# A change to a kernel

A Trainium2 kernel in raw Bass. Each change is traced through the code before it is run; then its result is given, and at the end why.

## The inputs

From the reference program:

~~~python
D_MODEL = 1024
BATCH = 1
SEQ = 512
DEPTH = 1
D_MIX = D_MODEL
ATTN_HEAD_DIM = 64
ATTN_HEADS = (D_MIX // 2) // ATTN_HEAD_DIM
ATTN_KV_HEADS = 2
ATTN_WIDTH = ATTN_HEADS * ATTN_HEAD_DIM
ATTN_KV_WIDTH = ATTN_KV_HEADS * ATTN_HEAD_DIM
WINDOW = 128
BLOCK = 128
ROPE_THETA = 10000.0
GLA_HEADS = 4
GLA_WIDTH = D_MIX - ATTN_WIDTH
GLA_DV = GLA_WIDTH // GLA_HEADS
GLA_DK = GLA_DV // 2
GLA_QK_WIDTH = GLA_HEADS * GLA_DK
GLA_GATE_RANK = 16
GLA_GATE_TAU = 16.0
GLA_CHUNK = 64
D_FF = 2816
PLE_DIM = 256
EPS = 1e-6
IN_SIZES = (ATTN_WIDTH, ATTN_KV_WIDTH, ATTN_KV_WIDTH,
            GLA_QK_WIDTH, GLA_QK_WIDTH, GLA_WIDTH, GLA_GATE_RANK, GLA_WIDTH)
D_IN = sum(IN_SIZES)
DEPTH_2 = 2
MEM_LEN = 256
BLOCK_Q = 128
CONV_W = 3
CONV_CH = D_MODEL // 2
DIFF_HEADS = 4
DIFF_HEAD_DIM = 64
DIFF_V_DIM = 2 * DIFF_HEAD_DIM
DIFF_QK = DIFF_HEADS * 2 * DIFF_HEAD_DIM
DIFF_WIDTH = DIFF_HEADS * DIFF_V_DIM
EVEN_IN = 3 * CONV_CH + 2 * DIFF_QK + DIFF_WIDTH
SB_HEADS = 16
def setup_inputs(seed=0):
    out = dict(first_inputs(seed))
    for name, value in second_inputs(seed + 1).items():
        if name != "x":
            out[name + "_2"] = value
    return out
def setup_inputs(seed=0):
    import zlib
    import numpy as np
    out = dict(_drawn_inputs(seed))
    spreads = {}
    factors = {'q_norm': 8.0,
     'k_norm': 7.386,
     'attn_sinks': 8.0,
     'ple_gate_norm': 4.704,
     'norm_xattn_2': 8.0,
     'norm_mem_2': 8.0,
     'norm_ffn_2': 3.997,
     'even_q_gain_2': 7.149,
     'even_k_gain_2': 7.4,
     'even_subln_2': 6.174,
     'x_q_gain_2': 8.0,
     'x_k_gain_2': 8.0}
    for name, (base, spread) in spreads.items():
        noise = np.random.default_rng([zlib.crc32(name.encode()), seed]).standard_normal(out[name].shape)
        drawn = base * np.exp(spread * noise) if base else spread * noise
        out[name] = __import__('jax').numpy.asarray(drawn.astype(out[name].dtype))
    for name, factor in factors.items():
        out[name] = (out[name] * factor).astype(out[name].dtype)
    return out
~~~

## The kernel

This version passes the check below. Parts that the changes do not touch are left out, as marked.

~~~python
from contextlib import ExitStack
import concourse.bass as bass
import numpy as np
from concourse import mybir
P = 128
SEQ = 512
D = 1024
KT = D // P
DFF = 2816
FT = DFF // P
EPS = 1e-6
NEG = -1e30
TILES = 16
SLAB = TILES * P
NB = SEQ // P
MEM = 256
# ... lines 17 to 21 left out
GROUPS = [8, 8, 6]
DOWN = KT // 2
MLP_SLABS = sum(GROUPS) + DOWN * len(GROUPS)
# ... lines 25 to 27 left out
EVEN_FIRST = 6
ODD_SLABS = 12
CROSS_SLABS = 12
# ... lines 31 to 38 stand in the diff
AT_CROSS1 = AT_ODD + ODD_SLABS + DOWN
AT_CONV1 = AT_CROSS1 + CROSS_SLABS + DOWN
SLABS = AT_CONV1 + MLP_SLABS
# ... lines 42 to 48 left out
CROSS_ITEMS = [(h, half) for h in range(4) for half in range(2)]
# ... lines 50 to 54 left out
CROSS_BESIDE = [("keys", 1), ("values", 1), ("keys", 2), ("keys", 3), ("half", 2), ("half", 2), ("half", 3), ("half", 3)]
CROSS_SUMS = {1: (1, False), 3: (2, True), 4: (3, False)}
CROSS_ENDS = {0: 6, 1: 7, 2: 8, 3: 9, 5: 10, 7: 11}
# ... lines 58 to 65 stand in the diff
    for c, n in enumerate(steps):
        for q in range(4):
            at.setdefault(i + q * n // 4, []).append(4 * c + q)
# ... lines 69 to 79 left out
    at, out = 0, {}
# ... lines 81 to 93 left out
    def done(self, sem):
        k = sem.name
        self.n[k] = self.n.get(k, 0) + 1
        self.eng.wait_ge(sem, self.i * self.per.get(k, 0) + self.n[k])
# ... lines 98 to 105 left out
def build(nc, wstream, gains, conv_w, lam_in, base, rope, later, gla_masks, alibi, gate_up,
          x_in, p_in, mem_in, out):
    ctx = ExitStack()
    with ctx:
        def sb(name, shape, dt=FP32, scope=ctx):
            return scope.enter_context(nc.sbuf_tensor(name, shape, dt))
        def sem(name):
            return ctx.enter_context(nc.semaphore(name))
# ... lines 114 to 118 left out
        op_hi = sb("op_hi", [P, KT, SEQ], FP32R)
        op_lo = sb("op_lo", [P, KT, SEQ], FP32R)
        x = sb("x", [P, KT, SEQ])
        w_raw = sb("w_raw", [P, 2, SLAB])
        w_hi = sb("w_hi", [P, 4, SLAB], FP32R)
        w_lo = sb("w_lo", [P, 4, SLAB], FP32R)
# ... lines 125 to 129 left out
        rs = sb("rs", [P, 2, SEQ])
        rs_x = sb("rs_x", [P, SEQ])
# ... lines 132 to 136 left out
        tmp = sb("tmp", [P, SEQ])
        def gcol(name, k=0, n=1):
            return g_sb[:, GAIN[name] + k:GAIN[name] + k + n]
        with ExitStack() as s:
# ... lines 141 to 150 stand in the diff
            m1_gq = sb("m1_gq", [P, 2, SEQ], FP32, s)
            m1_gk = sb("m1_gk", [P, 2, SEQ], FP32, s)
# ... lines 153 to 158 left out
            with ExitStack() as t:
# ... lines 160 to 166 left out
            with ExitStack() as t:
                gl_mask = sb("gl_mask", [P, (MASKED - 1) * P // 4], FP32, t)
                gl_state = sb("gl_state", [P, NB - 1, 2, P], FP32, t)
                gl_q = sb("gl_q", [P, 2, SEQ], FP32, t)
# ... lines 171 to 179 stand in the diff
            ev_k = sb("ev_k", [P, 4, SEQ], FP32, s)
            ev_v = sb("ev_v", [P, NB, SEQ], FP32, s)
# ... lines 182 to 186 left out
        with ExitStack() as s:
# ... lines 188 to 203 left out
        ps = ctx.enter_context(nc.psum_tensor("ps", [P, 8, SEQ], FP32))
# ... lines 205 to 208 left out
        half_done = sem("half_done")
# ... lines 210 to 212 left out
        slab_done = sem("slab_done")
        acc_free = sem("acc_free")
# ... lines 215 to 217 left out
        op_used = sem("op_used")
        op_hi_ready = sem("op_hi_ready")
        op_ready = sem("op_ready")
# ... lines 221 to 225 left out
        xsq_ready = sem("xsq_ready")
        xsq_used = sem("xsq_used")
        sums_summed = sem("sums_summed")
        rs_x_ready = sem("rs_x_ready")
        tile_ready = sem("tile_ready")
# ... lines 231 to 235 left out
        v_step = sem("v_step")
# ... lines 237 to 262 left out
        gl_u_ready = sem("gl_u_ready")
        gl_s_ready = sem("gl_s_ready")
# ... lines 265 to 270 stand in the diff
        lam_sums = sem("lam_sums")
        lam_exps = sem("lam_exps")
# ... lines 273 to 287 left out
        def pair_of(c):
            if AT_MIX1 + MIX1_FIRST <= c < AT_MIX1 + MIX1_FIRST + 2:
                return 0
            if AT_MIX1 + MIX1_SLABS <= c < AT_MIX1 + MIX1_SLABS + DOWN:
                return [5, 0, 2, 5][c - AT_MIX1 - MIX1_SLABS]
            if AT_EVEN + EVEN_FIRST <= c < AT_EVEN + EVEN_SLABS:
                return 2
            return 2 * (c % 2)
        def acc(c, j):
            return ps[:, pair_of(c) + j, :]
# ... lines 298 to 309 left out
            return ps[:, 4 + 2 * bp:6 + 2 * bp, :].rearrange("p c (a n) -> p (c a) n", n=P)
        def k_to_end():
# ... lines 312 to 317 stand in the diff
        @block.sync
        def _(sp):
# ... lines 320 to 339 left out
            for d in range(DOWN - 1):
                sp.wait_ge(acc_free, SLABS - DOWN + d + 3)
# ... lines 342 to 352 left out
        def _(pe):
            n = {"op": 0, "h": 0, "sq": 0, "job": 0, "rot": 0, "it": 0, "xsq": 0, "norm": 0, "pair": 0}
            mm_ = nc.tensor.matmul
            def start_slab(c, off=0):
                pe.wait_ge(w_ready, off + (c + 1))
                same = pair_of(c) == pair_of(c - 1)
                pe.wait_ge(acc_free, off + (c + (2 if same else 1)))
            def to_features(c, off=0, hi=op_hi, lo=op_lo, kt=KT, cols=SEQ, wait=None, last=False,
                            meanwhile=0, pieces=False):
                if not pieces:
                    start_slab(c, off)
                for k in range(kt):
                    if pieces and k % 2 == 0:
                        if k < KT - 2:
                            pe.wait_ge(piece_ready, (PIECES - 1) * c + k // 2 + 1)
                        else:
                            start_slab(c)
                    if meanwhile and 1 <= k <= meanwhile:
                        sum_squares(1)
                    if wait is not None:
                        pe.wait_ge(wait[0], wait[1] + (k + 1))
                    for j in range(2):
                        o, w = acc(c, j)[:, 0:cols], slice((j * kt + k) * P, (j * kt + k + 1) * P)
                        mm_(o, w_hi[:, c % 4, w], hi[:, k, 0:cols], start=(k == 0), stop=False)
                        mm_(o, w_hi[:, c % 4, w], lo[:, k, 0:cols], start=False, stop=False)
                        mm = mm_(o, w_lo[:, c % 4, w], hi[:, k, 0:cols], start=False, stop=(k == kt - 1))
                    if last and k < kt - 1:
                        mm.then_inc(op_used, 1)
                mm.then_inc(slab_done, 1)
# ... lines 382 to 403 left out
            def sum_rows(cols=SEQ, columns=True):
                n["xsq"] += KT
                pe.wait_ge(xsq_used, n["xsq"])
                if n["norm"]:
                    pe.wait_ge(rs_x_ready, n["norm"])
                if n["job"]:
                    pe.wait_ge(rs_ready, n["job"])
                mm = mm_(ps[:, SS, 0:cols], ones, sums[:, 0:cols], start=True, stop=True)
                if columns:
                    for b in range(cols // P):
                        mm = mm_(ps[:, 5, b:b + 1], sums[:, b * P:(b + 1) * P], ones[:, 0:1],
                                 start=True, stop=True)
                mm.then_inc(sums_summed, 1)
                n["norm"] += 1
            def sum_pair():
# ... lines 419 to 421 left out
                pe.wait_ge(sq_added, n["pair"])
                mm_(ps[:, JOB_BANKS[n["job"] % 2], :], ones, sq[:, n["sq"] % 2, :], start=True, stop=True
# ... lines 424 to 447 stand in the diff
                sum_rows(columns=False)
                with pe.Fori(0, 2) as i:
                    for f in range(1, 8):
                        up(at + f, 12 * i)
                    down(at + 8, 8, 12 * i, 8 * i + n["h"])
# ... lines 453 to 459 stand in the diff
                for d in range(DOWN):
                    to_features(at + d, wait=(op_ready, n["op"]) if d == 0 else None, last=(d == DOWN - 1),
                                meanwhile=heads if d == 0 else 0)
                n["op"] += KT
            def quarter_features(c, q):
# ... lines 465 to 472 left out
                if q == 3:
                    mm.then_inc(slab_done, 1)
            def eighth_features(c, e):
# ... lines 476 to 483 left out
                if e == 7:
                    mm.then_inc(slab_done, 1)
# ... lines 486 to 562 left out
            def slide_scores(i, t, b):
                lo = max(b - 1, 0) * P
# ... lines 565 to 653 left out
            def half_features(c, upper):
                for k in range(KT // 2 * upper, KT // 2 * (upper + 1)):
                    if not upper and c == AT_MIX1 + MIX1_SLABS:
                        if k:
                            sum_squares(1)
                        pe.wait_ge(op_ready, n["op"] + k + 1)
                    if upper:
                        pe.wait_ge(op_ready, n["op"] + k + 1)
# ... lines 662 to 666 left out
                if upper:
                    mm.then_inc(slab_done, 1)
# ... lines 669 to 673 left out
            pe.wait_ge(op_ready, n["op"] + 6)
            half_features(c + 1, 0)
            half_features(c, 1)
            half_features(c + 1, 1)
# ... lines 678 to 701 stand in the diff
                to_features(c + d, wait=(op_ready, n["op"]) if d == 0 else None)
                if d == 0:
                    sum_rows()
# ... lines 705 to 718 left out
            def diff_out(it, h, b):
                if b == 0 and h >= 1:
                    pe.wait_ge(tile_ready, TILES_DIFF + h)
# ... lines 722 to 731 left out
            def cross(at, layer):
# ... lines 733 to 788 left out
                for i in range(N + 2):
                    if i < N:
                        h, half = CROSS_ITEMS[i]
# ... lines 792 to 818 left out
                    if i >= 2:
                        h, half = CROSS_ITEMS[i - 2]
# ... lines 821 to 897 left out
        def _(act):
# ... lines 899 to 901 left out
            f_ = nc.scalar.activation
            def high(c, off=0, half=0):
                if c >= SLABS:
                    return
                act.wait_ge(w_landed[c % 2], 16 * half + 16 * (c // 2))
                if c >= 4:
                    act.wait_ge(slab_done, off + (c - 3))
                elif c == 3:
                    act.wait_ge(slab_done, off + 1)
                f_(w_hi[:, c % 4, :], w_raw[:, c % 2, :], ACT.Copy).then_inc(w_hi_ready, 1)
            def logs_and_exps():
                nc.scalar.preload_act_table_set("natural_log_exp_and_others")
            def load(name, dst, src):
                act.dma_start(dst, src).then_inc(aux[name], 16)
            def square(src):
                if n["sq"] >= 2:
                    act.wait_ge(sq_summed, n["sq"] - 1)
                f_(sq[:, n["sq"] % 2, 0:src.shape[1]], src, ACT.Square).then_inc(sq_ready, 1)
                n["sq"] += 1
            def square_made(src, slab=None):
                if slab is not None:
                    act.wait_ge(acc_free, slab + 3)
                else:
                    n["tile"] += 1
                    act.wait_ge(tile_ready, n["tile"])
                square(src)
            def inverse_rms(size, cols=SEQ, tiles=1, bank=None):
# ... lines 929 to 932 left out
                bank = JOB_BANKS[n["job"] % 2] if bank is None else bank
                o = rs[:, n["job"] % 2, 0:cols]
                f_(o, ps[:, bank, 0:cols], ACT.Ln, bias=gcol("eps"), scale=1.0 / size).then_inc(a_step, 1)
                done(a_step)
                f_(o, o, ACT.Exp, scale=-0.5).then_inc(rs_ready, 1)
                n["job"] += 1
            def square_sum(src):
                if n["xsq"] >= 2:
# ... lines 941 to 947 stand in the diff
                    if at:
                        act.wait_ge(acc_free, at - DOWN + k // 2 + 3)
                    else:
                        act.wait_ge(x_landed[k // 2], 16)
                for k in range(KT - 4):
                    updated(k)
                    if early:
                        high_part(k)
# ... lines 956 to 961 stand in the diff
                        act.wait_ge(op_used, n["used"])
                    if k >= KT - 4:
                        updated(k)
                    if k >= KT - 4 or not early:
                        high_part(k)
                    if k >= KT - 4:
                        square_sum(x[:, k, :])
                if not early:
                    n["used"] += 1
                if update is not None:
                    update()
                for k in range(KT - 2, KT):
                    updated(k)
                    high_part(k)
                for k in range(KT - 2, KT):
                    square_sum(x[:, k, :])
            def inverse_rms_x(row=rs_x, columns=rs_col[:, 0:NB]):
                n["norm"] += 1
                act.wait_ge(sums_summed, n["norm"])
                pairs = [(row[:], ps[:, SS, 0:row.shape[1]])]
                if columns is not None:
                    pairs.append((columns, ps[:, 5, 0:columns.shape[1]]))
                for dst, src in pairs:
                    f_(dst, src, ACT.Ln, bias=gcol("eps"), scale=1.0 / D).then_inc(a_step, 1)
                    done(a_step)
# ... lines 987 to 993 stand in the diff
                def finish_up(c, f, i):
                    if conv:
                        act.wait_ge(scaled_ready, 8 * i + (n["h"] + f + 1))
                        act.wait_ge(h_ready, 8 * i + (n["h"] + f))
                        for j in range(2):
                            if j:
                                act.wait_ge(acc_free, 12 * i + (c + 3))
                            tap = cw[:, bass.ds(8 * i + f, 1), j, 2:3].rearrange("p a b -> p (a b)")
                            f_(conv_buf[:, j, :], u_buf[:, j, :], ACT.Copy, scale=tap).then_inc(tap_ready, 1)
                        act.wait_ge(conv_ready, 8 * i + (n["conv"] + f + 1))
                        f_(sil[:, c % 2, :], conv_buf[:, 0, :], ACT.Silu).then_inc(sil_ready, 1)
                    else:
                        act.wait_ge(scaled_ready, 8 * i + (n["h"] + f + 1))
                        f_(sil[:, c % 2, :], sil[:, c % 2, :], ACT.Silu).then_inc(sil_ready, 1)
                def down(c, i, slabs=DOWN):
                    for d in range(slabs):
                        high(c + d + 3, 12 * i, 6 * i)
                high(at + 3)
                inverse_rms_x(columns=None)
                finish_up(at, 0, 0)
                with act.Fori(0, 2) as i:
                    for f in range(1, 8):
                        up(at + f, f, i)
                    down(at + 8, i)
# ... lines 1018 to 1027 stand in the diff
                for j in range(2):
                    o = s[:, it % ring, j, 0:width]
                    ins = f_(o, scores_of(it, j, width), ACT.Exp, bias=stat[:, st + 2 + j:st + 3 + j], scale=0.125,
                             accum_out=stat[:, st + 4 + j:st + 5 + j])
                    if sinks is not None:
                        ins = f_(stat[:, st + 6 + j:st + 7 + j], gcol("sinks", sinks + j), ACT.Exp,
                                 bias=stat[:, st + 2 + j:st + 3 + j])
                ins.then_inc(e_ready, 1)
            def copy_turned(it, pt, width, banks):
# ... lines 1037 to 1110 left out
            def to_end():
                act.wait_ge(gl_e_ready, 1)
                for t in range(2):
                    for b in range(NB):
                        at = slice(b * P, (b + 1) * P)
                        ins = f_(m1_la[:, t, at], m1_b[:, t, at], ACT.Exp, scale=-1.0,
# ... lines 1117 to 1126 left out
            for t in range(2):
                f_(sq[:, t, 0:(NB - 1) * P], ps[:, 4 + t, 0:(NB - 1) * P], ACT.Copy).then_inc(gl_kn_ready, 1)
            def gl_cornered(l):
                half = 1 << (l - 1)
                for bp in range(2):
# ... lines 1132 to 1134 left out
                    for j in range(0, P, 2 * half):
                        ins = f_(gl_a[j:j + half, bp, :, j + half:j + 2 * half],
                                 gl_raw(bp)[j:j + half, :, j + half:j + 2 * half], ACT.Copy)
                    ins.then_inc(gl_c_ready, 1)
# ... lines 1139 to 1146 left out
            f_(m1_gog[:], m1_gog[:], ACT.Silu).then_inc(silu_ready, 1)
            logs_and_exps()
            high(AT_MIX1 + MIX1_FIRST + 3 + 3)
# ... lines 1150 to 1154 left out
                inverse_rms(P)
            for d in range(DOWN - 1):
# ... lines 1157 to 1183 stand in the diff
            c = AT_EVEN
            high(c + 3)
            inverse_rms_x()
            act.wait_ge(aux["bias"], 16)
            for h in range(4):
                ins = f_(ev_bias[:, h, :], ev_s[:, h // 2, h % 2, :], ACT.Copy)
            ins.then_inc(bias_ready, 1)
            for d in range(1, 5):
                high(c + d + 3)
# ... lines 1193 to 1198 left out
            f_(stat[:, 32:34], stat[:, 32:34], ACT.Exp).then_inc(lam_exps, 1)
# ... lines 1200 to 1211 left out
            def cross(at, layer):
# ... lines 1213 to 1237 left out
                for i in range(N + 1):
                    if i < N:
# ... lines 1240 to 1242 left out
                        for j in range(2):
                            ins = f_(cr_s[:, it % 2, j, :], ps[:, 4 + i % 2, j * MEM:(j + 1) * MEM], ACT.Exp,
# ... lines 1245 to 1306 left out
        def _(dve):
# ... lines 1308 to 1320 left out
            def apply(dst, src, gain, cols=SEQ, last=True):
                dve.wait_ge(rs_ready, n["job"] + 1)
                ins = v.scalar_tensor_tensor(dst, src, gain, rs[:, n["job"] % 2, 0:cols], ALU.mult, ALU.mult)
                if last:
                    ins.then_inc(rs_used, 1)
                    done(rs_used)
                    n["job"] += 1
                else:
                    ins.then_inc(v_step, 1)
                    done(v_step)
            def low_part(name, k):
# ... lines 1332 to 1334 left out
                v.scalar_tensor_tensor(op_lo[:, k, :], x[:, k, :], gcol(name, k), op_hi[:, k, :].bitcast(FP32),
                                       ALU.mult, ALU.subtract).then_inc(op_ready, 1)
                done(op_ready)
            def add_squares(k, cols=SEQ):
                src = sq[:, n["xsq"] % 2, 0:cols]
                n["xsq"] += 1
                dve.wait_ge(xsq_ready, n["xsq"])
                if k == 0:
                    if n["sums"]:
                        dve.wait_ge(sums_summed, n["sums"])
                    n["sums"] += 1
                    v.tensor_copy(sums[:, 0:cols], src).then_inc(xsq_used, 1)
# ... lines 1347 to 1357 stand in the diff
                for k in range(KT - 4, KT - 2):
                    low_part(name, k)
                    add_squares(k)
                update()
                for k in range(KT - 2, KT):
                    low_part(name, k)
                for k in range(KT - 2, KT):
                    add_squares(k)
            def use_rs_x():
                n["norm"] += 1
                dve.wait_ge(rs_x_ready, n["norm"])
# ... lines 1369 to 1373 left out
            def onto_x(c, d, off=0, half=1.0):
                dve.wait_ge(slab_done, off + (c + 1))
                for j in range(2):
                    ins = v.scalar_tensor_tensor(x[:, 2 * d + j, :], acc(c, j), half, x[:, 2 * d + j, :],
                                                 ALU.mult, ALU.add)
                    if j:
                        ins.then_inc(acc_free, 1)
                        done(acc_free)
                    else:
                        ins.then_inc(v_step, 1)
                        done(v_step)
            def keep(c, dsts, scale=None):
                dve.wait_ge(slab_done, c + 1)
                for j, dst in enumerate(dsts):
                    rows = dst.shape[0]
                    if scale is None:
                        ins = v.tensor_tensor(dst, acc(c, j)[0:rows, :], rs_x[0:rows, :], ALU.mult)
                    else:
                        ins = v.scalar_tensor_tensor(dst, acc(c, j), scale, rs_x[:], ALU.mult, ALU.mult)
                    if j == len(dsts) - 1:
                        ins.then_inc(acc_free, 1)
                        done(acc_free)
                    else:
                        ins.then_inc(v_step, 1)
                        done(v_step)
            def keep_rows(c, dst, cols=256):
                dve.wait_ge(slab_done, c + 1)
                v.tensor_tensor(dst, acc_rows(c)[:, :, 0:cols], rs_rows(NB, cols), ALU.mult).then_inc(acc_free, 1)
                done(acc_free)
            def low(c, off=0):
                if c >= SLABS:
                    return
# ... lines 1406 to 1420 stand in the diff
                        if j:
                            dve.wait_ge(slab_done, SLABS)
                        else:
                            dve.wait_ge(half_done, 1)
                        v.scalar_tensor_tensor(x[:, k, :], acc(SLABS - 1, j), scale, x[:, k, :], ALU.mult, ALU.add
# ... lines 1426 to 1432 stand in the diff
                        v.tensor_tensor(u_buf[:, 0, :], acc(c, 0), rs_x[:], ALU.mult).then_inc(scaled_ready, 1)
                        done(scaled_ready)
                        v.tensor_tensor(u_buf[:, 1, :], acc(c, 1), rs_x[:], ALU.mult).then_inc(acc_free, 1)
                        done(acc_free)
                        for j in range(2):
                            dve.wait_ge(tap_ready, 16 * i + (n["taps"] + 2 * f + j + 1))
                            buf, u = conv_buf[:, j, :], u_buf[:, j, :]
                            w1, w0 = (cw[:, bass.ds(8 * i + f, 1), j, t:t + 1].rearrange("p a b -> p (a b)")
                                      for t in (1, 0))
                            v.scalar_tensor_tensor(buf[:, 1:SEQ], u[:, 0:SEQ - 1], w1, buf[:, 1:SEQ],
                                                   ALU.mult, ALU.add).then_inc(v_step, 1)
                            done(v_step)
                            v.scalar_tensor_tensor(buf[:, 2:SEQ], u[:, 0:SEQ - 2], w0, buf[:, 2:SEQ],
                                                   ALU.mult, ALU.add).then_inc(v_step if j else conv_ready, 1)
                            done(v_step if j else conv_ready)
                        value = conv_buf[:, 1, :]
                    else:
                        v.tensor_tensor(sil[:, c % 2, :], acc(c, 0), rs_x[:], ALU.mult).then_inc(scaled_ready, 1)
                        done(scaled_ready)
                        v.tensor_tensor(tmp[:], acc(c, 1), rs_x[:], ALU.mult).then_inc(acc_free, 1)
# ... lines 1453 to 1455 left out
                    v.tensor_tensor(tmp[:], sil[:, c % 2, :], value, ALU.mult).then_inc(v_step, 1)
                    done(v_step)
                    slot = f % 8
                    v.tensor_copy(h_hi[:, slot, :], tmp[:]).then_inc(v_step, 1)
# ... lines 1460 to 1469 left out
                with dve.Fori(0, 2) as i:
                    mine.enter(i, per)
                    for f in range(1, 8):
                        up(at + f, f, i)
                        low(at + f + 3, 12 * i)
                    for d in range(DOWN):
                        onto_x(at + 8 + d, d, 12 * i, scale)
                        low(at + 8 + d + 3, 12 * i)
                    up(at + 12, 8, i)
                    low(at + 12 + 3, 12 * i)
                mine.leave(2)
                for f in range(1, GROUPS[2]):
                    up(at + 24 + f, 16 + f, 0)
# ... lines 1483 to 1489 stand in the diff
                mx, negm = stat[:, st:st + 2], stat[:, st + 2:st + 4]
                v.tensor_reduce(mx, ps[:, 4 + 2 * (it % 2):6 + 2 * (it % 2), 0:width], AX, ALU.max).then_inc(v_step, 1)
                done(v_step)
                if sinks is None:
# ... lines 1494 to 1498 left out
            def probabilities(it, s, width, sinks=False, lam=None, ring=3):
# ... lines 1500 to 1502 left out
                if sinks:
                    v.tensor_tensor(total, total, stat[:, st + 6:st + 8], ALU.add).then_inc(v_step, 1)
# ... lines 1505 to 1638 left out
            def gl_decays(l):
                half, size = 1 << (l - 1), 1 << l
# ... lines 1641 to 1656 left out
            def gl_scaled(l):
                half, size = 1 << (l - 1), 1 << l
# ... lines 1659 to 1669 left out
            def gl_masked(l):
                for bp in range(2):
                    dve.wait_ge(gl_p_ready, 2 * l + bp + 1)
                    if l == 0:
                        ins = v.tensor_tensor(gl_a[:, bp, :, :], gl_raw(bp), spread(ident, 8), ALU.mult)
                    else:
                        ins = v.copy_predicated(gl_a[:, bp, :, :], spread(level_mask(l), 8), gl_raw(bp))
                    ins.then_inc(gl_a_ready, 1)
                    done(gl_a_ready)
            def gl_states():
# ... lines 1680 to 1682 left out
                for b in range(2, NB):
                    for t in range(2):
                        ins = v.scalar_tensor_tensor(gl_state[:, b - 1, t, :], gl_state[:, b - 2, t, :],
# ... lines 1686 to 1714 left out
            for h in range(4):
                apply(tmp[:], ps[:, h, :], gcol("gla_out"))
                v.tensor_tensor(tmp[:], tmp[:], m1_gog[:, h, :], ALU.mult).then_inc(v_step, 1)
                done(v_step)
                operand(4 + h, tmp[:])
            low(c + 12)
            update_and_norm(AT_MIX1 + MIX1_SLABS, "ffn2")
# ... lines 1722 to 1771 stand in the diff
            def convolve(d):
                c = AT_EVEN + EVEN_FIRST
                dve.wait_ge(slab_done, c + d + 1)
                v.tensor_tensor(ev_c[:, 0, :], acc(c + d, 0), rs_x[:], ALU.mult).then_inc(v_step, 1)
                done(v_step)
                v.tensor_tensor(ev_c[:, 1, :], acc(c + d, 1), rs_x[:], ALU.mult).then_inc(acc_free, 1)
# ... lines 1778 to 1784 left out
                for back in (1, 2):
                    v.scalar_tensor_tensor(y[:, back:SEQ], u[:, 0:SEQ - back], tap[2 - back],
                                           y[:, back:SEQ], ALU.mult, ALU.add).then_inc(v_step, 1)
                    done(v_step)
            def out_gate(d):
                c = AT_EVEN + EVEN_FIRST
                dve.wait_ge(slab_done, c + 4 + d + 1)
                for j in range(2):
                    t = 2 * d + j
                    v.tensor_tensor(ev_y[:, t, :], ev_y[:, t, :], rs_x[:], ALU.mult).then_inc(v_step, 1)
                    done(v_step)
                    ins = v.tensor_tensor(ev_y[:, t, :], ev_y[:, t, :], acc(c + 4 + d, j), ALU.mult)
                    if j:
                        ins.then_inc(acc_free, 1)
# ... lines 1799 to 1951 left out
            def softplus(t, kb):
                i, at, w = NB * t + NB - 1 - kb, cut_at(t, kb), SEQ - kb * P
                b = Z_BANKS[i % len(Z_BANKS)]
                buf, hi = od_s[:, :, at:at + w], od_hi[:, :, at:at + w]
# ... lines 1956 to 1985 left out
def _tiles(w, columns):
    kt = w.shape[0] // P
# ... lines 1988 to 2009 left out
def _mlp(up_a, up_b, down):
    a = _tiles(up_a, [up_a[:, i:i + P] for i in range(0, DFF, P)])
    b = _tiles(up_b, [up_b[:, i:i + P] for i in range(0, DFF, P)])
    out, f = [], 0
    for size in GROUPS:
        out += [_pair(a[f + i], b[f + i]) for i in range(size)]
        rows = down[f * P:(f + size) * P]
        out += _features(rows)
        f += size
    return out
def _by_partition(v):
    return np.asarray(v).reshape(-1, P).T
def _shape_constants():
# ... lines 2023 to 2036 left out
    for l in range(1, MASKED):
        size, half = 1 << l, 1 << (l - 1)
# ... lines 2039 to 2044 left out
def lay_out(i):
    w_in = i["w_in"][0]
    aq, ak, av, gq, gk, gv, glr, gog = np.split(w_in, np.cumsum([512, 128, 128, 256, 256, 512, 16])[:7], axis=1)
    order = [h for t in range(4) for h in (t, t + 4)]
    aq = aq.reshape(D, 8, 64)[:, order].reshape(D, 512)
    w_out = i["w_out"][0]
    w_out = np.concatenate([w_out[:512].reshape(8, 64, D)[order].reshape(512, D), w_out[512:]])
    kg = _tiles(w_in, [ak, glr])
# ... lines 2053 to 2062 stand in the diff
    for t in range(4):
        slabs += _features(np.concatenate([ew[:, 512 + t * P:512 + (t + 1) * P],
                                           ew[:, 1024 + t * P:1024 + (t + 1) * P]], axis=1))
    slabs += _features(ew[:, 0:512])
    slabs += _features(i["even_w_out_2"][0])
# ... lines 2068 to 2074 left out
    def conv(l):
# ... lines 2076 to 2127 left out
~~~

## The check

Each version is built for the chip and then run in the instruction-level simulator with its race detector on. The run must end, and the outputs must be finite and agree with the reference within bounds. A version can fail by a data race, a semaphore race, a deadlock, NaN or inf, wrong values, a read of memory that it has not written, or a refusal by the build. The simulator fills memory that was never written with NaN and refuses most reads of bytes that still belong to an earlier tile.

## Change 1, to the kernel above

~~~diff
--- before.py
+++ after.py
@@ -31,8 +31,9 @@
 AT_MLP1 = 0
 AT_MIX1 = AT_MLP1 + MLP_SLABS
 AT_MLP2 = AT_MIX1 + MIX1_SLABS + DOWN
-AT_PLE = AT_MLP2 + MLP_SLABS
-AT_EVEN = AT_PLE + 1 + DOWN
+AT_EMB = AT_MLP2 + MLP_SLABS - DOWN
+AT_PLE = AT_MLP2 + MLP_SLABS + 1
+AT_EVEN = AT_PLE + DOWN
 AT_CROSS0 = AT_EVEN + EVEN_SLABS + DOWN
 AT_CONV0 = AT_CROSS0 + CROSS_SLABS + DOWN
 AT_ODD = AT_CONV0 + MLP_SLABS
@@ -58,8 +59,7 @@
 PAIRS = KT
 SOFTPLUS_LINEAR = 30.0
 Z_BANKS = [4, 6, 0]
-TILES_PLE = 0
-TILES_DIFF = TILES_PLE + KT - 1
+TILES_DIFF = 0
 LEVELS = 7
 def spread_quarters(steps):
     at, ends, i = {}, {}, 0
@@ -141,10 +141,12 @@
             h_hi = sb("h_hi", [P, 8, SEQ], FP32R, s)
             h_lo = sb("h_lo", [P, 8, SEQ], FP32R, s)
             sil = sb("sil", [P, 2, SEQ], FP32, s)
-            conv_buf = sb("conv_buf", [P, 2, SEQ], FP32, s)
-            u_buf = sb("u_buf", [P, 2, SEQ], FP32, s)
-            cw = sb("cw", [P, FT, 2, 3], FP32, s)
-            pl_p = sb("pl_p", [P, 2, SEQ], FP32, s)
+            with ExitStack() as t:
+                conv_buf = sb("conv_buf", [P, 2, SEQ], FP32, t)
+                u_buf = sb("u_buf", [P, 2, SEQ], FP32, t)
+                cw = sb("cw", [P, FT, 2, 3], FP32, t)
+                pl_p = sb("pl_p", [P, 2, SEQ], FP32, t)
+            pl_e = sb("pl_e", [P, KT, SEQ], FP32, s)
             pl_hi = sb("pl_hi", [P, 2, SEQ], FP32R, s)
             pl_lo = sb("pl_lo", [P, 2, SEQ], FP32R, s)
         with ExitStack() as s:
@@ -171,9 +173,7 @@
                 gl_k = sb("gl_k", [P, 2, SEQ], FP32, t)
                 gl_a = sb("gl_a", [P, 2, 8, P], FP32, t)
         with ExitStack() as s:
-            pl_e = sb("pl_e", [P, KT, SEQ], FP32, s)
             pl_g = sb("pl_g", [P, 2, SEQ], FP32, s)
-            rs_emb = sb("rs_emb", [P, SEQ], FP32, s)
         with ExitStack() as s:
             ev_y = sb("ev_y", [P, 4, SEQ], FP32, s)
             ev_q = sb("ev_q", [P, 4, SEQ], FP32, s)
@@ -265,6 +265,8 @@
         gl_o_ready = sem("gl_o_ready")
         p_cut = sem("p_cut")
         emb_done = sem("emb_done")
+        emb_kept = sem("emb_kept")
+        gate_half = sem("gate_half")
         gate_scaled = sem("gate_scaled")
         gated = sem("gated")
         bias_ready = sem("bias_ready")
@@ -312,6 +314,10 @@
             return m1_c[:, 0:2 * SEQ].rearrange("p (t n) -> p t n", t=2)
         def keys_bank(at):
             return 2 * (at % 2)
+        rs_emb = rs[:, 0, :]
+        def emb_bank(o):
+            b = pair_of(AT_EMB)
+            return ps[:, [b, b + 1, 5, 6, 7][o % 5], :]
         def spread(ap, n):
             return ap.unsqueeze(1).to_broadcast([ap.shape[0], n, ap.shape[1]])
         block = ctx.enter_context(nc.Block())
@@ -424,24 +430,40 @@
                     ).then_inc(sq_summed, 2)
                 n["sq"] += 2
                 n["job"] += 1
-            def by_halves(c, kt):
+            def by_halves(c, kt, half, hi=h_hi, lo=h_lo, last=False):
                 start_slab(c)
                 for j in range(2):
                     for k in range(kt):
                         o, w = acc(c, j), slice((j * kt + k) * P, (j * kt + k + 1) * P)
-                        mm_(o, w_hi[:, c % 4, w], h_hi[:, k, :], start=(k == 0), stop=False)
-                        mm_(o, w_hi[:, c % 4, w], h_lo[:, k, :], start=False, stop=False)
-                        mm = mm_(o, w_lo[:, c % 4, w], h_hi[:, k, :], start=False, stop=(k == kt - 1))
-                    mm.then_inc(slab_done if j else half_done, 1)
-            def mlp(at):
+                        mm_(o, w_hi[:, c % 4, w], hi[:, k, :], start=(k == 0), stop=False)
+                        mm_(o, w_hi[:, c % 4, w], lo[:, k, :], start=False, stop=False)
+                        mm = mm_(o, w_lo[:, c % 4, w], hi[:, k, :], start=False, stop=(k == kt - 1))
+                        if last and j and k < kt - 1:
+                            mm.then_inc(op_used, 1)
+                    mm.then_inc(slab_done if j else half, 1)
+            def embeddings(c):
+                start_slab(c)
+                pe.wait_ge(p_cut, 2)
+                for o in range(KT):
+                    if o >= 5:
+                        pe.wait_ge(emb_kept, o - 4)
+                    for k in range(2):
+                        w = slice((o * 2 + k) * P, (o * 2 + k + 1) * P)
+                        mm_(emb_bank(o), w_hi[:, c % 4, w], pl_hi[:, k, :], start=(k == 0), stop=False)
+                        mm_(emb_bank(o), w_hi[:, c % 4, w], pl_lo[:, k, :], start=False, stop=False)
+                        mm = mm_(emb_bank(o), w_lo[:, c % 4, w], pl_hi[:, k, :], start=False, stop=(k == 1))
+                    mm.then_inc(emb_done if o < KT - 1 else slab_done, 1)
+            def mlp(at, emb=False):
                 def up(c, off=0, wait=None, pieces=False):
                     to_features(c, off, wait=wait, pieces=pieces)
-                def down(c, size, off, h):
+                def down(c, size, off, h, emb=False):
                     for d in range(DOWN):
                         if c + d == SLABS - 1:
-                            by_halves(c + d, size)
+                            by_halves(c + d, size, half_done)
                         else:
                             to_features(c + d, off, h_hi, h_lo, size, wait=(h_ready, h) if d == 0 else None)
+                        if emb and d == 0:
+                            sum_rows(columns=False)
                 up(at, wait=(op_ready, n["op"]), pieces=(at == 0))
                 if at == 0:
                     pe.wait_ge(base_landed, 16)
@@ -453,7 +475,9 @@
                     up(at + 12, 12 * i)
                 for f in range(1, GROUPS[2]):
                     up(at + 24 + f)
-                down(at + 24 + GROUPS[2], GROUPS[2], 0, n["h"] + 16)
+                if emb:
+                    embeddings(AT_EMB)
+                down(at + 24 + GROUPS[2] + emb, GROUPS[2], 0, n["h"] + 16, emb)
                 n["op"] += KT
                 n["h"] += FT
             def project(at, heads=0):
@@ -678,24 +702,12 @@
             for d in range(2, DOWN):
                 to_features(c + d, last=(d == DOWN - 1))
             n["op"] += KT
-            mlp(AT_MLP2)
-            c = AT_PLE
-            start_slab(c)
-            pe.wait_ge(p_cut, 2)
-            for o in range(KT):
-                if o >= 2:
-                    pe.wait_ge(tile_ready, TILES_PLE + o - 1)
-                for k in range(2):
-                    w = slice((o * 2 + k) * P, (o * 2 + k + 1) * P)
-                    mm_(acc(c, o % 2), w_hi[:, c % 4, w], pl_hi[:, k, :], start=(k == 0), stop=False)
-                    mm_(acc(c, o % 2), w_hi[:, c % 4, w], pl_lo[:, k, :], start=False, stop=False)
-                    mm = mm_(acc(c, o % 2), w_lo[:, c % 4, w], pl_hi[:, k, :], start=False, stop=(k == 1))
-                mm.then_inc(emb_done if o < KT - 1 else slab_done, 1)
+            mlp(AT_MLP2, True)
+            to_features(AT_PLE, wait=(op_ready, n["op"]))
             sum_rows(columns=False)
-            to_features(AT_PLE + 1, wait=(op_ready, n["op"]))
-            sum_rows(columns=False)
-            for d in range(1, DOWN):
-                to_features(AT_PLE + 1 + d, last=(d == DOWN - 1))
+            for d in range(1, DOWN - 1):
+                to_features(AT_PLE + d)
+            by_halves(AT_PLE + DOWN - 1, KT, gate_half, op_hi, op_lo, last=True)
             n["op"] += KT
             c = AT_EVEN
             for d in range(4):
@@ -941,7 +953,7 @@
                     act.wait_ge(xsq_used, n["xsq"] - 1)
                 f_(sq[:, n["xsq"] % 2, 0:src.shape[1]], src, ACT.Square).then_inc(xsq_ready, 1)
                 n["xsq"] += 1
-            def norm_x(name, at, early, update=None):
+            def norm_x(name, at, early, update=None, half=None):
                 def high_part(k):
                     f_(op_hi[:, k, :], x[:, k, :], ACT.Copy, scale=gcol(name, k)).then_inc(op_hi_ready, 1)
                 def updated(k):
@@ -956,6 +968,8 @@
                     square_sum(x[:, k, :])
                 if at:
                     high(at + 2)
+                if half is not None:
+                    half()
                 for k in range(KT - 2):
                     if not early:
                         n["used"] += 1
@@ -987,7 +1001,7 @@
                 for dst, _ in pairs:
                     ins = f_(dst, dst, ACT.Exp, scale=-0.5)
                 ins.then_inc(rs_x_ready, 1)
-            def mlp(at, conv=False):
+            def mlp(at, conv=False, emb=False):
                 def up(c, f, i):
                     high(c + 3, 12 * i, 6 * i)
                     finish_up(c, f, i)
@@ -1018,10 +1032,25 @@
                     up(at + 12, 8, i)
                 for f in range(1, GROUPS[2]):
                     up(at + 24 + f, 16 + f, 0)
-                down(at + 24 + GROUPS[2], 0, DOWN - 1)
+                logs_and_exps()
+                if emb:
+                    high(AT_EMB + 3)
+                    for o in range(KT):
+                        if o < KT - 1:
+                            act.wait_ge(emb_done, o + 1)
+                        else:
+                            act.wait_ge(slab_done, AT_EMB + 1)
+                        square_sum(emb_bank(o))
+                        if o < KT - 1:
+                            f_(pl_e[:, o, :], emb_bank(o), ACT.Copy).then_inc(emb_kept, 1)
+                    high(AT_EMB + 4)
+                    high(AT_EMB + 5)
+                    inverse_rms_x(rs_emb, None)
+                    high(AT_EMB + 6)
+                else:
+                    down(at + 24 + GROUPS[2], 0, DOWN - 1)
                 n["h"] += FT
                 n["conv"] += FT if conv else 0
-                logs_and_exps()
             def exponentials(it, s, width, sinks=None, ring=3):
                 act.wait_ge(m_ready, it + 1)
                 st = 10 * (it % 3)
@@ -1157,27 +1186,18 @@
                 high(AT_MIX1 + MIX1_SLABS + d + 3)
             norm_x("ffn2", AT_MLP2, False)
             load("p", pl_p[:].rearrange("p a n -> p (a n)"), p_in)
-            mlp(AT_MLP2)
+            mlp(AT_MLP2, emb=True)
             norm_x("ple_gate", AT_PLE, True)
             high(AT_PLE + 3)
-            for k in range(KT):
-                if k < KT - 1:
-                    n["tile"] += 1
-                    act.wait_ge(tile_ready, n["tile"])
-                else:
-                    act.wait_ge(acc_free, AT_PLE + 3)
-                square_sum(pl_e[:, k, :])
-                if k == 1:
-                    inverse_rms_x(columns=None)
-            inverse_rms_x(rs_emb, None)
-            def gate(d):
-                for j in range(2):
-                    act.wait_ge(gate_scaled, 2 * d + j + 1)
-                    f_(pl_g[:, j, :], pl_g[:, j, :], ACT.Sigmoid).then_inc(gated, 1)
-            for d in range(DOWN - 1):
-                high(AT_PLE + 1 + d + 3)
-                gate(d)
-            norm_x("mix0", AT_EVEN, False, lambda: gate(DOWN - 1))
+            inverse_rms_x(columns=None)
+            def gate(k):
+                act.wait_ge(gate_scaled, k + 1)
+                f_(pl_g[:, k % 2, :], pl_g[:, k % 2, :], ACT.Sigmoid).then_inc(gated, 1)
+            for k in range(KT - 2):
+                if k in (0, 2):
+                    high(AT_PLE + k // 2 + 4)
+                gate(k)
+            norm_x("mix0", AT_EVEN, False, lambda: gate(KT - 1), lambda: gate(KT - 2))
             logs_and_exps()
             load("bias", ev_s[:, 0:2, :, :].rearrange("p a b n -> p (a b n)"), alibi)
             load("lam", ev_lam[:].rearrange("p a n -> p (a n)"), lam_in)
@@ -1347,11 +1367,13 @@
                 else:
                     v.tensor_tensor(sums[:, 0:cols], sums[:, 0:cols], src, ALU.add).then_inc(xsq_used, 1)
                 done(xsq_used)
-            def norm_x(name, update, early=False):
+            def norm_x(name, update, early=False, half=None):
                 for k in range(KT - 4):
                     if early:
                         low_part(name, k)
                     add_squares(k)
+                if half is not None:
+                    half()
                 if not early:
                     for k in range(KT - 4):
                         low_part(name, k)
@@ -1406,15 +1428,15 @@
                 dve.wait_ge(w_hi_ready, off + (c + 1))
                 v.tensor_tensor(w_lo[:, c % 4, :], w_raw[:, c % 2, :], w_hi[:, c % 4, :].bitcast(FP32),
                                 ALU.subtract).then_inc(w_ready, 1)
-            def update_and_norm(c, name, scale=1.0, also=None, early=False, first=0):
+            def update_and_norm(c, name, scale=1.0, early=False, first=0, beside=None):
                 for d in range(DOWN - 1):
                     onto_x(c + d, d, 0, scale)
                     if d >= first:
                         low(c + d + 3)
+                    if beside is not None:
+                        beside(d)
                 def last():
                     onto_x(c + DOWN - 1, DOWN - 1, 0, scale)
-                    if also is not None:
-                        also()
                 if name is None:
                     for j in range(2):
                         k = KT - 2 + j
@@ -1426,7 +1448,7 @@
                                                ).then_inc(acc_free if j else half_kept, 1)
                 else:
                     norm_x(name, last, early)
-            def mlp(at, name, conv=False, scale=0.5, also=None):
+            def mlp(at, name, conv=False, scale=0.5, emb=False):
                 def up(c, f, i):
                     dve.wait_ge(slab_done, 12 * i + (c + 1))
                     if conv:
@@ -1483,7 +1505,14 @@
                     low(at + 24 + f + 3)
                 n["h"] += FT
                 n["taps"] += 2 * FT if conv else 0
-                update_and_norm(at + 24 + GROUPS[2], name, scale, also, early=True)
+                if emb:
+                    for o in range(KT):
+                        add_squares(o)
+                    v.tensor_copy(pl_e[:, KT - 1, :], emb_bank(KT - 1)).then_inc(acc_free, 1)
+                    done(acc_free)
+                    low(AT_EMB + 3)
+                update_and_norm(at + 24 + GROUPS[2] + emb, name, scale, early=True,
+                                beside=scale_embedding if emb else None)
             def maxima(it, width, sinks=None):
                 dve.wait_ge(s_ready, it + 1)
                 st = 10 * (it % 3)
@@ -1722,50 +1751,53 @@
             dve.wait_ge(aux["p"], 16)
             for k in range(2):
                 cut(pl_p[:, k, :], pl_hi[:, k, :], pl_lo[:, k, :], p_cut)
-            def keep_embedding(first, end):
-                for o in range(first, end):
-                    if o < KT - 1:
-                        dve.wait_ge(emb_done, o + 1)
-                    else:
-                        dve.wait_ge(slab_done, AT_PLE + 1)
-                    v.tensor_copy(pl_e[:, o, :], acc(AT_PLE, o % 2)).then_inc(
-                        tile_ready if o < KT - 1 else acc_free, 1)
-                    done(tile_ready if o < KT - 1 else acc_free)
-            mlp(AT_MLP2, "ple_gate", also=lambda: keep_embedding(0, 3))
-            keep_embedding(3, KT)
-            low(AT_PLE + 2)
-            for k in range(KT):
-                add_squares(k)
-            low(AT_PLE + 3)
-            use_rs_x()
-            use_rs_x()
-            def gate(d):
-                c = AT_PLE + 1 + d
-                for j in range(2):
-                    k = 2 * d + j
-                    v.scalar_tensor_tensor(pl_e[:, k, :], pl_e[:, k, :], gcol("ple", k), rs_emb[:], ALU.mult,
+            def scale_embedding(d):
+                if d == 0:
+                    return
+                if d == 1:
+                    use_rs_x()
+                    dve.wait_ge(emb_kept, KT - 1)
+                for k in range(4 * (d - 1), 4 * d):
+                    v.scalar_tensor_tensor(pl_e[:, k, :], pl_e[:, k, :], gcol("ple", k), rs_emb, ALU.mult,
                                            ALU.mult).then_inc(v_step, 1)
                     done(v_step)
-                dve.wait_ge(slab_done, c + 1)
-                for j in range(2):
-                    v.tensor_tensor(pl_g[:, j, :], acc(c, j), rs_x[:], ALU.mult).then_inc(gate_scaled, 1)
-                    done(gate_scaled)
-                for j in range(2):
-                    k = 2 * d + j
-                    dve.wait_ge(gated, k + 1)
-                    v.tensor_tensor(tmp[:], pl_g[:, j, :], pl_e[:, k, :], ALU.mult).then_inc(v_step, 1)
+            mlp(AT_MLP2, "ple_gate", emb=True)
+            low(AT_PLE + 2)
+            use_rs_x()
+            low(AT_PLE + 3)
+            def gate(k):
+                c = AT_PLE + k // 2
+                if c == AT_EVEN - 1 and k % 2 == 0:
+                    dve.wait_ge(gate_half, 1)
+                else:
+                    dve.wait_ge(slab_done, c + 1)
+                v.tensor_tensor(pl_g[:, k % 2, :], acc(c, k % 2), rs_x[:], ALU.mult).then_inc(gate_scaled, 1)
+                done(gate_scaled)
+            def onto_x_gated(k):
+                dve.wait_ge(gated, k + 1)
+                v.tensor_tensor(tmp[:], pl_g[:, k % 2, :], pl_e[:, k, :], ALU.mult).then_inc(v_step, 1)
+                done(v_step)
+                ins = v.tensor_tensor(x[:, k, :], x[:, k, :], tmp[:], ALU.add)
+                if k % 2:
+                    ins.then_inc(acc_free, 1)
+                    done(acc_free)
+                else:
+                    ins.then_inc(v_step, 1)
                     done(v_step)
-                    ins = v.tensor_tensor(x[:, k, :], x[:, k, :], tmp[:], ALU.add)
-                    if j:
-                        ins.then_inc(acc_free, 1)
-                        done(acc_free)
-                    else:
-                        ins.then_inc(v_step, 1)
-                        done(v_step)
+            def half():
+                gate(KT - 2)
+                onto_x_gated(KT - 2)
+            def last():
+                gate(KT - 1)
+                onto_x_gated(KT - 1)
             for d in range(DOWN - 1):
-                gate(d)
-                low(AT_PLE + 4 + d)
-            norm_x("mix0", lambda: gate(DOWN - 1))
+                gate(2 * d)
+                gate(2 * d + 1)
+                onto_x_gated(2 * d)
+                onto_x_gated(2 * d + 1)
+                if d < DOWN - 2:
+                    low(AT_PLE + 4 + d)
+            norm_x("mix0", last, half=half)
             low(AT_EVEN + 2)
             use_rs_x()
             c = AT_EVEN
@@ -2053,10 +2085,10 @@
     slabs = _mlp(i["ffn1_w_gate"][0], i["ffn1_w_up"][0], i["ffn1_w_down"][0])
     slabs += _features(aq) + [_pair(kg[0], kg[1])] + _positions(np.concatenate([av, gv[:, :P]], axis=1))
     slabs += _features(gq) + _features(gk) + _positions(gv[:, P:]) + _features(gog) + _features(w_out)
-    slabs += _mlp(i["ffn2_w_gate"][0], i["ffn2_w_up"][0], i["ffn2_w_down"][0])
     proj = i["ple_w_proj"][0]
     pt = _tiles(proj, [proj[:, k:k + P] for k in range(0, D, P)])
-    slabs += [np.concatenate([t.reshape(P, 2 * P) for t in pt], axis=1)]
+    ffn2 = _mlp(i["ffn2_w_gate"][0], i["ffn2_w_up"][0], i["ffn2_w_down"][0])
+    slabs += ffn2[:-DOWN] + [np.concatenate([t.reshape(P, 2 * P) for t in pt], axis=1)] + ffn2[-DOWN:]
     slabs += _features(i["ple_w_gate"][0])
     ew = i["even_w_in_2"][0]
     slabs += _features(ew[:, 1536:2560]) + _positions(ew[:, 2560:3072])
~~~

### Trace

1. The diff in order.
- Constants: AT_EMB is inserted before the last DOWN of MLP2, AT_PLE moves by one, TILES_PLE goes.
- SBUF: conv_buf, u_buf, cw, pl_p go into an inner stack; pl_e follows at their offset; rs_emb becomes `rs[:, 0, :]`.
- Semaphores emb_kept and gate_half; `emb_bank` over two accumulator banks and 5, 6, 7.
- PE: `by_halves` takes operands, `embeddings` is new, `mlp(emb)`, gate section.
- ACT: `norm_x(half)`, mlp tail, gate per k.
- DVE: `norm_x(half)`, `beside`, mlp tail, scale_embedding, gates.
- lay_out: the projection slab moves ahead of the last DOWN slabs of ffn2.

2. Slab numbers. With M = AT_MLP2 and MLP_SLABS = 22 + 12 = 34: AT_EMB = M+30, last downs M+31..M+34, AT_PLE = M+35, AT_EVEN = M+39. Old AT_EVEN was M+34+1+4 = M+39, so later slabs and their parity stay. `ffn2[:-DOWN]` is 30 slabs, then the projection, then four. The stream agrees.

3. Is any slab split twice or skipped? ACT: `up(at + 24 + f)` ends with high(M+32). Then AT_EMB+3..+6 gives M+33..M+36, norm_x gives AT_PLE+2 = M+37, then AT_PLE+3 = M+38, the loop at k=0 and 2 gives M+39 and M+40, norm_x "mix0" M+41. DVE: low up to M+32, AT_EMB+3 = M+33, update_and_norm(M+31) d=0..2 gives M+34..M+36, then AT_PLE+2, +3, AT_PLE+4, +5, AT_EVEN+2 = M+41. Both run without gap, in the same order.

4. Embedding banks. Output o uses b, b+1, 5, 6, 7, b, b+1, 5. `start_slab` waits acc_free c+1, which is slab c-2 freed given the count's offset of two (`slab + 3` means slab freed), so b and b+1 are free. Reuse: o=5 waits emb_kept 1 (copy of 0), o=6 waits 2, o=7 waits 3 (copy of 2, bank 5). ACT's square comes before the copy, and the Trainium skill's tensor-engine page gives ACT a strict FIFO, so the copy's increment covers the square.
   The last older users of 5 and 6 are the mix's output slabs, on pair 5 in `pair_of`, and those of 7 are the mix jobs; the results of both fed op_ready before MLP2. The bank rule holds: PE writes another bank than ACT reads.

5. Does slab M+32, on banks b and b+1 again, overwrite outputs 5 and 6 too soon? It waits acc_free of the embedding slab, given by DVE's `v.tensor_copy(pl_e[:, KT - 1, :], emb_bank(KT - 1))`, after add_squares(7), which needs the square of o=7, queued behind the copy of o=6. Closed. ACT and DVE both read bank 5 for o=7, but DVE only after that square incremented xsq_ready. Slab M+31 uses the other pair.

6. Cycle hunt in the tail. PE embeddings needs low(M+30), issued at f=3, and p_cut 2, done before mlp. ACT high(M+33) needs slab M+29. Squares pair with DVE's add_squares, whose first waits the ffn2 sums. high(M+34) needs the embedding slab; high(M+35) needs M+31, which needs low(M+31), acc_free of M+29 and h_ready, all earlier on DVE. PE's emb sum_rows needs eight xsq_used, given. inverse_rms_x follows. high(M+36) needs M+32, which needs the DVE copy and low(M+32). DVE's low(M+35) needs high(M+35), ahead of inverse_rms_x on ACT; `use_rs_x` then gets its increment. No wait closes on itself.

7. Norm counts. PE sums: ffn2, emb, PLE; ACT inverse: ffn2, emb (into rs_emb), PLE (into rs_x); DVE use_rs_x follows the same order. xsq totals are eight each. SS is rewritten only after rs_x_ready. rs[:, 0] was last read in the mix stage; DVE's scale reads it after use_rs_x, and later rs jobs on ACT come after ACT has waited gate_scaled, which DVE issues after the scaling.

8. Who writes pl_e? ACT writes 0..6, DVE writes 7. `dve.wait_ge(emb_kept, KT - 1)` asks for 7, the exact total. DVE scales 0..3 at d=1 and 4..7 at d=2, and waits after each. All eight are scaled before any gate reads.

9. Aliasing. pl_e is 16 KiB over conv_buf 4, u_buf 4, cw 528 bytes, pl_p 4 KiB, and pushes pl_hi and pl_lo up by under 4 KiB. pl_p's last read is `cut`, which precedes p_cut, PE and emb_done, hence ACT's first pl_e write. pl_g aliases h_hi at the scope start; gate(0) waits slab M+35 done, after the last h_hi read. Is cw loaded before pl_e is written? Its load is left out. The ev scope starts at the same base and holds 32 KiB in ev_y, ev_q, ev_k and ev_v before its other buffers, and cw sits at 44 KiB; an early load would probably be trampled there already. Not shown to fail. The bias and lam loads come after norm_x "mix0", when acc_free for k=7 covers the last pl_e read. The full space total cannot be formed.

10. Gate loop. d=0: DVE scales k=0, 1 into pl_g[0], pl_g[1], ACT Sigmoids on gate_scaled 1, 2, DVE adds on gated 1, 2. k=2 reuses pl_g[0] after gated 1 was waited and its product done. ACT's k=5 ends before norm_x; DVE's d=2 likewise. acc_free comes once per slab, at odd k, after both bank reads.

11. Last slab in halves. gate_half fires when bank j=0 is complete; DVE reads it while PE writes the other bank. The op_used increments come on j=1, k<7, seven of them, as in to_features, and at j=1 operand k has been read for both outputs.
   ACT in norm_x: squares x[0..3], high(M+41) needs slab M+37, then half gate(6), then op_used waits. DVE: add_squares 0..3, half, then low parts. Gate(6) needs only j=0 and DVE's scaling; no ACT wait before it depends on DVE past half. Gate(7) needs slab_done, then acc_free lets k=6, 7 through. Counts reach gate_scaled 8 and gated 8.

12. tile_ready: the PLE increments, waits and n["tile"] all go together; TILES_DIFF falls from 7 to 0. `also` is replaced along with both printed uses. Moving logs_and_exps ahead of down puts it after the last Silu; Square and Copy are not anchors of a set. Operands are legal: ACT and DVE read PSUM into fp32 SBUF, one PSUM input each.

13. Weighing: counts, banks and aliases close on printed lines. The riskiest new access is slab M+32 over outputs 5 and 6, closed by the acc_free on DVE's copy of output 7. What remains open is the unseen cw load and the space total. The forecast is that the run ends with matching values.

Verdict before the run: it passes the check (chance of passing: 85 in 100).

### Result

The version passed the check. It also gave the right result on a Trainium2 chip.

## Why change 1 passed

A near version failed with a data race:

~~~text
PsumBankConflict: PSUM bank conflict (core 0): DVE READ(ps) and the earlier Activation READ(ps) both use PSUM bank 5, partitions 0-31, and nothing orders them: the earlier instruction is Activation instruction #353 and engine DVE is only synchronized with Activation instructions through #351.
Prior Instruction I-11830 : ACT Activation wait:S[xsq_used]>=30 out=[dt.float32@sq_set+512:[[1024, 128], [1, 512]]] in=[dt.float32@ps_set+2560:[[4096, 128], [1, 512]], 0, 1, 0] func=ActivationFunctionType.Square  update:S[xsq_ready]++1
[cut]
~~~

From that version to this one:

~~~diff
--- before.py
+++ after.py
@@ -1507,10 +1507,8 @@
                 n["taps"] += 2 * FT if conv else 0
                 if emb:
-                    for o in range(KT - 1):
+                    for o in range(KT):
                         add_squares(o)
-                    dve.wait_ge(slab_done, AT_EMB + 1)
                     v.tensor_copy(pl_e[:, KT - 1, :], emb_bank(KT - 1)).then_inc(acc_free, 1)
                     done(acc_free)
-                    add_squares(KT - 1)
                     low(AT_EMB + 3)
                 update_and_norm(at + 24 + GROUPS[2] + emb, name, scale, early=True,
~~~

The tightest place is output 7 in bank 5, since `emb_bank(7)` takes index 7 % 5 = 2. Two engines read it: ACT in `square_sum(emb_bank(o))`, and DVE in `v.tensor_copy(pl_e[:, KT - 1, :], emb_bank(KT - 1))`. The PSUM skill page says two engines on one bank and quadrant collide, reads against reads included.

In this version `for o in range(KT): add_squares(o)` precedes the copy. The eighth add waits on xsq_ready, which ACT's eighth Square increments on completion, so that read is over before DVE reads the bank.

The near version added seven squares, then waited `dve.wait_ge(slab_done, AT_EMB + 1)` and copied, with `add_squares(KT - 1)` afterwards. slab_done says only that PE has filled the bank; ACT waits for the same count before its Square, so both engines could read together. The message names this: DVE READ(ps) against an Activation Square, bank 5. Its input offset 2560 = 5 × 512 is bank 5. DVE was synchronized with Activation through #351 while the Square is #353; the instruction between is likely the Copy of output 6, which increments emb_kept, not xsq_ready.

The deciding rule is in the message and the skill page alike.

The trace in hindsight. The forecast was right. Step 5 decided it: "DVE only after that square incremented xsq_ready" names exactly the order that the near version lacked. Step 9 left two doubts open, the load of cw, whose lines are left out, and the full space total; the simulator pass settles both for the build and the simulator. Its remark that an early load "would probably be trampled there already" was a guess. Step 4 rested on left-out lines for the older users of banks 5, 6 and 7. The correct chip run shows the right result there; it does not prove each order.

To carry over. When two engines read one PSUM bank, check that the second reader waits on the first reader's completion; a wait on the matmul that filled the bank orders neither reader against the other.
